# A change to a kernel

A Trainium2 kernel in raw Bass. Each change is traced through the code before it is run; then its result is given, and at the end why.

## The inputs

From the reference program:

~~~python
D_MODEL = 1024
BATCH = 1
SEQ = 256
DEPTH = 2
GRID_W = 64
CTX_LEN = 256
NA_HEAD_DIM = 64
NA_HEADS = (D_MODEL // 2) // NA_HEAD_DIM
NA_WIDTH = NA_HEADS * NA_HEAD_DIM
NA_KH = 8
NA_KW = 16
ML_HEAD_DIM = 128
ML_HEADS = (D_MODEL // 2) // ML_HEAD_DIM
ML_WIDTH = ML_HEADS * ML_HEAD_DIM
ML_CHUNK = 128
ML_GATE_CAP = 15.0
AB_IN_WIDTH = 3 * NA_WIDTH + 4 * ML_WIDTH + 4 * ML_HEADS
RW_HEAD_DIM = 64
RW_HEADS = D_MODEL // RW_HEAD_DIM
RW_DECAY_LORA = 64
RW_AAA_LORA = 64
RW_GATE_LORA = 160
RW_GN_EPS = 64e-5
D_FF = 4 * D_MODEL
ROPE_BASE = 10000.0
NORM_EPS = 1e-6
N_EVEN = (DEPTH + 1) // 2
N_ODD = DEPTH // 2
BLOCK = 128
D_FF_2 = 2816
EPS = 1e-6
SB_HEADS = 8
SB_HEAD_DIM = 64
SB_WIDTH = SB_HEADS * SB_HEAD_DIM
SG_GROUPS = 8
SG_GROUP_DIM = 64
SG_WIDTH = SG_GROUPS * SG_GROUP_DIM
SG_CHUNK = 128
EVEN_IN = 3 * SB_WIDTH + 2 * SG_WIDTH
EVEN_MIX = SB_WIDTH + SG_WIDTH
MLA_HEADS = 16
MLA_NOPE = 64
MLA_ROPE = 32
MLA_QK = MLA_NOPE + MLA_ROPE
MLA_V = 64
MLA_Q_LORA = 512
def setup_inputs(seed=0):
    out = dict(first_inputs(seed))
    for name, value in second_inputs(seed + 1).items():
        if name != "x":
            out[name + "_2"] = value
    return out
def setup_inputs(seed=0):
    import zlib
    import numpy as np
    out = dict(_drawn_inputs(seed))
    spreads = {}
    factors = {'na_q_norm': 8.0,
     'na_k_norm': 8.0,
     'na_rpb': 8.0,
     'ml_head_norm': 8.0,
     'rw_w1': 8.0,
     'rw_w2': 8.0,
     'rw_a0': 7.715,
     'rw_lnx_w': 6.427,
     'rw_lnx_b': 8.0,
     'ffn_pre_norm_2': 5.851,
     'mix_norm_2': 4.069,
     'sgu_ln_gain_2': 8.0,
     'sgu_ln_bias_2': 8.0,
     'mla_q_lora_gain_2': 8.0,
     'mla_kv_lora_gain_2': 8.0,
     'mla_q_gain_2': 8.0,
     'mla_k_gain_2': 8.0,
     'xmem_norm_2': 8.0,
     'xmem_mem_norm_2': 8.0,
     'xmem_q_gain_2': 8.0,
     'xmem_k_gain_2': 8.0,
     'ffn_post_norm_2': 7.003}
    for name, (base, spread) in spreads.items():
        noise = np.random.default_rng([zlib.crc32(name.encode()), seed]).standard_normal(out[name].shape)
        drawn = base * np.exp(spread * noise) if base else spread * noise
        out[name] = jnp.asarray(drawn.astype(out[name].dtype))
    for name, factor in factors.items():
        out[name] = (out[name] * factor).astype(out[name].dtype)
    return out
~~~

## The kernel

This version passes the check below. Parts that the changes do not touch are left out, as marked.

~~~python
from contextlib import ExitStack
import numpy as np
import concourse.bass as bass
from concourse import mybir
ALU = mybir.AluOpType
ACT = mybir.ActivationFunctionType
F32 = mybir.dt.float32
F32R = mybir.dt.float32r
I32 = mybir.dt.int32
AX = mybir.AxisListType
P = 128
T = 256
D = 1024
# ... lines 14 to 23 left out
def constant_blocks():
# ... lines 25 to 46 left out
        before = s64 > t64 if z == 0 else s64 < t64
        blocks[f"ab{z}"] = np.concatenate([before & same, before & wide & ~same, before & ~wide], axis=1)
    sel = np.zeros((P, 4, P))
    for h in range(4):
        sel[h, h] = 1.0
# ... lines 52 to 81 left out
    def wait_ge(self, sem, value):
        if self.passed.get(sem.name, 0) < value:
            self.eng.wait_ge(sem, value)
            self.passed[sem.name] = value
def bidir_dual_stack(nc, a, out, scratch_mod, scratch_rpb, noted):
    const_at, n_const = constant_columns()
    with ExitStack() as ctx:
# ... lines 89 to 95 left out
        def stage(side, name):
            stages[side.name] = name
# ... lines 98 to 102 left out
        def up(side, event=None):
            name = f"{stages[side.name]}_by_{side.name}"
            own[side.name] = (add(name, 1, event), count[name])
            return own[side.name][0], 1
        def landing(event):
            return add("landed_" + str(event).replace(" ", "_"), 16, ("dma", event))
        def latest(side):
            return own[side.name]
        def when(event):
            if noted is None:
                return sem("uncounted"), 1
            name, value = noted[event]
            return sem(name), value
        def also(event, same):
            now[event] = now[same]
        def bank(b, tile):
            last, tiles[b] = tiles.get(b), tile
            return (sem("setup_by_pe"), 0) if last is None else when(("read", last))
        x = sb("x", [P, 2, D])
        cx = sb("cx", [P, 2, D])
        sc2 = sb("sc2", [P, 3, 512])
# ... lines 124 to 128 left out
        stat = sb("stat", [P, 256])
# ... lines 130 to 133 left out
        with ExitStack() as same_place:
            hT = same_place.enter_context(nc.sbuf_tensor("hT", [P, KT, 2 * T], F32))
            ring = same_place.enter_context(nc.sbuf_tensor("ring", [P, RING, SLAB], F32))
            arena = same_place.enter_context(nc.sbuf_tensor("arena", [P, ARENA], F32))
            sc = same_place.enter_context(nc.sbuf_tensor("sc", [P, 6, 512], F32))
# ... lines 139 to 142 left out
        psum = ctx.enter_context(nc.psum_tensor("psum", [P, 8, 512], F32))
        def cst(name, n=P):
            at, w = const_at[name]
            return const[0:n, at:at + w]
# ... lines 147 to 154 left out
        ident = cst("ident")
# ... lines 156 to 302 left out
                            ins.then_inc(*up(pe, (name, "full", n, tiles[t])))
                    if k0 + nk == kt:
                        ins.then_inc(*up(pe, (name, "full", n, tiles[1])))
# ... lines 306 to 325 left out
        def norm_pool(pool, key):
# ... lines 327 to 329 left out
            nc.gpsimd.tensor_scalar(s[:, 2:4], s[:, 0:2], 1.0 / D, EPS, ALU.mult, ALU.add).then_inc(*up(pool))
# ... lines 331 to 379 left out
        def squares_act(act, key, name, n, t):
# ... lines 381 to 383 left out
            nc.scalar.activation(sc[:, 4 + n, :], norm_tile(key, t)[:, 512 * n:512 * n + 512], ACT.Square,
                                 scale=D ** -0.5, accum_out=s[:, 2 * t + n:2 * t + n + 1]).then_inc(*up(act, (key, "squares", n, t)))
# ... lines 386 to 514 left out
        def first_mod_dve(dve):
# ... lines 516 to 520 left out
            def modulated(k):
                dve.wait_ge(*when(("read", ("L0a", k // 2))))
                dve.wait_ge(*when(("read", ("C0a", k // 2))))
                for v in range(2):
                    h = hT[:, k, 256 * v:256 * v + 256]
                    shift = mcol(0, v, 0)
                    nc.vector.tensor_scalar(h, h, plus1[v][:, k:k + 1], shift[:, k:k + 1], ALU.mult, ALU.add)\
                        .then_inc(*up(dve, ("first", k) if v else None))
            def low_x(k):
                dve.wait_ge(*when(("first high", k)))
                nc.vector.tensor_tensor(hT_parts[:, k, :], hT[:, k, :], ab_high_x.bitcast(F32)[:, k, :], ALU.subtract)\
                    .then_inc(*up(dve, ("first", "low", k)))
# ... lines 533 to 537 left out
        def first_high_act(act):
            stage(act, "norm")
            for k in range(KT):
                act.wait_ge(*when(("first", k)))
                nc.scalar.copy(ab_high_x[:, k, :], hT[:, k, :]).then_inc(*up(act, ("first high", k)))
# ... lines 543 to 565 left out
                            ins.then_inc(*up(pe, (name, "full", n // 512, tile)))
                    if k0 + nk == kt:
                        ins.then_inc(*up(pe, (name, "full", n // 512, tiles[-1])))
# ... lines 569 to 585 left out
        def const_sp(sp):
            n = const_at["headones"][0]
            nc.sync.dma_start(const[:, n:], a["const"][:, n:])\
                .then_inc(landing("const rest"), 16)
# ... lines 590 to 618 left out
        def bias_pool(pool):
# ... lines 620 to 625 left out
            for r in range(4):
                qt, r2 = divmod(r, 2)
                nc.gpsimd.dma_start(nab[64 * r2:64 * r2 + 64, qt, :, :, :].rearrange("p a b c -> p (a b) c"), bass.AP(tensor=scratch_rpb.tensor, offset=(3 - r) * 8 * 64 * 127 + 63,
                                  ap=[[126, 64], [64 * 127, 32], [1, 64]]))\
                    .then_inc(landing("bias"), 16)
            pool.wait_ge(*when(("dma", "bias")))
            pool.wait_ge(*when(("dma", "const rest")))
            nc.gpsimd.tensor_tensor(
                nab.rearrange("p a b c d -> p (a b c) d"),
                nab.rearrange("p a b c d -> p (a b c) d"),
                cst("window_add").unsqueeze(1).to_broadcast([P, 64, 64]), ALU.add).then_inc(*up(pool, "bias ready"))
            pool.wait_ge(*latest(pool))
        def setup_pe(pe):
            pe.wait_ge(*when(("dma", "const")))
            for i, (rows, ev) in enumerate(((ROWS_A, "vec_a"), (ROWS_B, "vec_b"))):
# ... lines 641 to 643 left out
                nc.tensor.transpose(psum[:, i, 0:n], sc[0:n, i, 0:P], ident[0:n, 0:n]).then_inc(*up(pe, ("vec", "turned", i)))
# ... lines 645 to 648 left out
                nc.vector.tensor_copy(col[:, 0:n], psum[:, i, 0:n]).then_inc(*up(dve, ("read", ("vec", i))))
# ... lines 650 to 702 left out
        def ada_sum_pe(pe, part, b):
            stage(pe, "ada")
            layer, n0, ns, base = ADA_PARTS[part]
            pe.wait_ge(*bank(b, ("sum", part)))
            nc.tensor.matmul(psum[0:2 * ns, b, :], cst("fold")[:, 0:2 * ns], ada_groups, start=True, stop=True)\
                .then_inc(*up(pe, ("sum full", part)))
        def ada_sum_act(act, part, b):
            stage(act, "ada")
            layer, n0, ns, base = ADA_PARTS[part]
            act.wait_ge(*when(("sum full", part)))
            nc.scalar.copy(adab[base:base + 2 * ns, :], psum[0:2 * ns, b, :]).then_inc(*up(act, ("read", ("sum", part))))
# ... lines 714 to 723 left out
        def ada_store_pool(pool, part):
            stage(pool, "ada")
            layer, n0, ns, base = ADA_PARTS[part]
            pool.wait_ge(*when(("read", ("sum", part))))
# ... lines 728 to 741 left out
        kb = area(8192, 4, 512)
# ... lines 743 to 783 left out
        def ab_in_pe(pe):
            stage(pe, "ab")
            for i, n in enumerate(AB_ORDER):
                for h in range(1 if n == 7 else 2):
# ... lines 788 to 799 left out
                    for k in range(4 * h, 4 * h + 4):
                        if i == 0:
                            pe.wait_ge(*when(("first", "low", k)))
# ... lines 803 to 883 left out
        def qk_turn_act(act):
            stage(act, "qk")
            for i in (6, 7):
                at = ROWS_A["na_q"] + i % 2
                act.wait_ge(*when(("qk", "turned", i)))
                nc.scalar.activation((qaT, kaT)[i % 2][:, :, P * (i // 2):P * (i // 2) + P],
                                     psum[:, 4 + i % 4, :].rearrange("p (f t) -> p f t", f=4),
                                     ACT.Copy, scale=colA[:, at:at + 1]).then_inc(*up(act, ("read", ("qkT", i))))
# ... lines 892 to 914 left out
        def att_pe(pe, key, units, needs=(), queue=None, each=0, every=1):
# ... lines 916 to 944 left out
            for step, i in unit_tick(len(units), scores, None, turn, values):
                step(i)
                if queue is not None and step is values and i % every == every - 1:
                    fill(pe, queue, each)
        def att_dve(dve, key, units, scale, probs=True, after_first=(), mem_after={}, rows=None):
            stage(dve, "att")
            def maximum(i):
# ... lines 952 to 959 left out
                if u["bias"] is None:
                    nc.vector.tensor_reduce(m, b[:, 0:n], AX.X, ALU.max, negate=True).then_inc(*up(dve))
                    dve.wait_ge(*latest(dve))
                    nc.vector.tensor_scalar(nm, m, u.get("scale", scale), None, ALU.mult).then_inc(*up(dve, (key, "max", i)))
                    dve.wait_ge(*latest(dve))
                else:
# ... lines 966 to 968 left out
                    for w, bias in u["bias"]:
                        if bias is None:
                            ins = nc.vector.tensor_scalar(s[:, at:at + w], b[:, at:at + w], scale, None, ALU.mult)
                        else:
                            o, y = s[:, at:at + w], b[:, at:at + w]
                            if len(bias.shape) == 3:
                                o, y = (v.rearrange("p (a b) -> p a b", b=bias.shape[2]) for v in (o, y))
                            ins = nc.vector.scalar_tensor_tensor(o, y, scale, bias, ALU.mult, ALU.add)
# ... lines 977 to 981 left out
            def normalise(i):
# ... lines 983 to 986 left out
                nc.vector.reciprocal(ri, rs).then_inc(*up(dve))
# ... lines 988 to 990 left out
                nc.vector.tensor_scalar(sc2[:, i % 2, 0:n], sc[:, 2 + i % 2, 0:n], ri, None, ALU.mult).then_inc(*up(dve, (key, "probs", i)))
                dve.wait_ge(*latest(dve))
            for step, i in unit_tick(len(units), maximum, normalise):
                step(i)
                if step is normalise and i in mem_after:
                    mem_out_dve(dve, 1, mem_after[i])
                    stage(dve, "att")
                if step is normalise and rows is not None and i in (5, 7):
                    out_low_dve(dve, rows, i - 5, 2)
            if rows is not None:
                for k in (4, 6):
                    out_low_dve(dve, rows, k, 2)
        def att_act(act, key, units, scale, needs=(), rows=None):
# ... lines 1004 to 1006 left out
            def exponent(i):
# ... lines 1008 to 1013 left out
                src = psum[:, i % 2, 0:n] if u["bias"] is None else sc[:, i % 2, 0:n]
                nc.scalar.activation(sc[:, 2 + i % 2, 0:n], src, ACT.Exp, bias=nm,
                                            scale=u.get("scale", scale) if u["bias"] is None else 1.0,
                                            accum_out=stat[:, 104 + i % 4:105 + i % 4]).then_inc(*up(act, (key, "exp", i)))
                if u["bias"] is None:
                    also(("read", (key, "s", i)), (key, "exp", i))
            def out(i):
                att_out(act, key, units, i)
                if rows is not None and i % 2:
# ... lines 1023 to 1042 left out
        def out_low_dve(dve, name, k, n=1):
# ... lines 1044 to 1046 left out
            nc.vector.tensor_tensor(hT_parts[:, k:k + n, 0:256], hT[:, k:k + n, 0:256],
                                    out_high.bitcast(F32)[:, k:k + n, :], ALU.subtract)\
# ... lines 1049 to 1060 left out
        def na_units():
            us = []
            for h in range(8):
                for qt in range(2):
                    r, f = head_rows(h), h // 2
                    us.append(dict(keys=512, qk=[(qaT[r, f, P * qt:P * qt + P], kaT[r, f, :])],
                                   bias=[(256, nab[:, qt, :, h, :]), (256, None)],
# ... lines 1068 to 1070 left out
        def ctx_units():
            us = []
            for h in range(8):
                for qt in range(2):
                    r, f = head_rows(h), h // 2
                    us.append(dict(keys=256, qk=[(qaT[r, f, 256 + P * qt:256 + P * qt + P], kaT[r, f, 256:512])],
                                   bias=None, v=[(lambda k, h=h: va[:, 2 + k, 64 * h:64 * h + 64], r.start)],
                                   dst=[hT[r, f, 256 + P * qt:256 + P * qt + P]]))
            return us
        na, cxa = na_units(), ctx_units()
        R0 = 14352
        gi = area(R0, 2, 512)
        gl = area(R0 + 1024, 2, 512)
        gb = area(R0 + 2048, 2, 512)
        gm = area(R0 + 3072, 2, 512)
# ... lines 1086 to 1091 stand in the diff
        qbT = area(0, 4, 512)
        kbT = area(2048, 4, 512)
        mlc = sc2[:, 2, 0:128].rearrange("p (q z t h) -> p q z t h", q=4, z=2, t=4)
        dec = sc2[:, 2, 128:160].rearrange("p (h z t) -> p h z t", h=4, z=2)
        hs = area(4096, 4, 4, 128)
        mlW = sc[:, 0:2, :]
        mlK = sc[:, 2:4, :]
        mlX = sc[:, 4, :]
        mlC = sc2[:, 0:2, 0:129]
        mlY = sc2[:, 0:2, 256:385]
        rope_t = sc2
        ORDER = ((2, 3, 0, 1), (3, 2, 1, 0))
        def gates_act(act):
# ... lines 1105 to 1108 left out
            for g in range(4):
                rows = slice(32 * g, 32 * g + 4)
                nc.scalar.activation(capped[g], psum[rows, 4, :], ACT.Tanh, bias=stat[rows, 204:205],
                                            scale=1 / 15.0).then_inc(*up(act, ("read", "gates") if g == 3 else None))
                act.wait_ge(*latest(act))
        def softplus_act(act):
# ... lines 1115 to 1118 left out
            for z in range(2):
                nc.scalar.activation(gl[0:4, z, :], capped[2 * z + 1], ACT.Exp, scale=-15.0).then_inc(*up(act))
                act.wait_ge(*latest(act))
            nc.scalar.activation(gl[0:4], gl[0:4], ACT.Ln, bias=1.0).then_inc(*up(act, "softplus f"))
# ... lines 1123 to 1132 left out
        def decay_dve(dve):
            stage(dve, "decay")
            dve.wait_ge(*when("softplus f"))
            nc.vector.memset(mlD[0:4, 0, 0:128], 0.0).then_inc(*up(dve))
# ... lines 1137 to 1139 left out
            for z in range(2):
                for t in range(4):
                    s = slice(P * t, P * t + P)
                    nc.vector.tensor_tensor_scan(scan_view(gb[0:4, z, s], z), mlD[0:4, 0, 0:128],
                                                        scan_view(gl[0:4, z, s], z), 0.0, ALU.add, ALU.subtract).then_inc(*up(dve))
                    dve.wait_ge(*latest(dve))
            for z in range(2):
                nc.vector.scalar_tensor_tensor(gi[0:4, z, :], capped[2 * z], 15.0, gb[0:4, z, :],
                                                      ALU.mult, ALU.subtract).then_inc(*up(dve))
                dve.wait_ge(*latest(dve))
            for j in range(4):
                for z in range(2):
                    t = ORDER[z][j]
                    s = slice(P * t, P * t + P)
                    last = P * t + (127 if z == 0 else 0)
                    g = scan_view(gi[0:4, z, s], z)
                    m0 = mst[0:4, z, j:j + 1]
                    nc.vector.tensor_tensor_scan(scan_view(gm[0:4, z, s], z), g, g, m0, ALU.max, ALU.max).then_inc(*up(dve))
                    dve.wait_ge(*latest(dve))
                    nc.vector.tensor_tensor(mst[0:4, z, j + 1:j + 2], gb[0:4, z, last:last + 1],
                                                   gm[0:4, z, last:last + 1], ALU.add).then_inc(*up(dve))
                    dve.wait_ge(*latest(dve))
                    nc.vector.tensor_scalar(gw[0:4, z, s], gi[0:4, z, s], gm[0:4, z, last:last + 1], None,
                                                   ALU.subtract).then_inc(*up(dve))
                    dve.wait_ge(*latest(dve))
# ... lines 1165 to 1170 stand in the diff
            act.wait_ge(*when("exponents"))
            nc.scalar.activation(gw[0:4], gw[0:4], ACT.Exp).then_inc(*up(act))
            act.wait_ge(*latest(act))
            nc.scalar.activation(gv[0:4], gv[0:4], ACT.Exp, scale=-1.0).then_inc(*up(act))
            act.wait_ge(*latest(act))
            nc.scalar.activation(ge[0:4], ge[0:4], ACT.Exp, scale=-1.0).then_inc(*up(act, "gate rows"))
            act.wait_ge(*latest(act))
        def decay_pe(pe):
            stage(pe, "decay")
            pe.wait_ge(*when("gate rows"))
            pe.wait_ge(*bank(1, "gate columns"))
            for q, src in enumerate((gi, gw, gv, ge)):
                for z in range(2):
                    for t in range(4):
                        at = 32 * q + 16 * z + 4 * t
                        nc.tensor.transpose(psum[:, 1, at:at + 4], src[0:4, z, P * t:P * t + P], ident[0:4, 0:4])
            sel = cst("select4").rearrange("p (h m) -> p h m", h=4)
            for h in range(4):
                for z in range(2):
                    rows = gv[0:4, z, :].rearrange("p (t s) -> p t s", s=P)[:, :, (127 if z == 0 else 0)]
                    at = 128 + 8 * h + 4 * z
                    ins = nc.tensor.matmul(psum[:, 1, at:at + 4], sel[0:4, h, :], rows, start=True, stop=True)
            ins.then_inc(*up(pe, "gate columns full"))
# ... lines 1194 to 1199 stand in the diff
            for event in [("read", ("ab_in", n, t)) for n in (3, 4) for t in range(2)]:
                pool.wait_ge(*when(event))
            for t in range(4):
                pool.wait_ge(*when(("ab_in", "full", 6, t)))
            for y in (qb, kb):
                for t in range(2):
                    v = y[:, t, :].rearrange("p (h c u f) -> p h c u f", h=4, c=2, u=2)
                    c = cst("cos2d")[:, 64 * t:64 * t + 64].rearrange("p (c f) -> p c f", c=2)
                    s = cst("sin2d")[:, 64 * t:64 * t + 64].rearrange("p (c f) -> p c f", c=2)
                    tmp = [hT[:, 4 + j, 0:256].rearrange("p (h c f) -> p h c f", h=4, c=2) for j in range(4)]
                    for c_ in range(2):
                        for j, (half_, w) in enumerate(((0, c), (1, s), (0, s), (1, c))):
                            nc.gpsimd.tensor_tensor(tmp[j][:, :, c_, :], v[:, :, c_, half_, :],
                                                           w[:, c_, :].unsqueeze(1).to_broadcast([P, 4, 32]), ALU.mult).then_inc(*up(pool))
                            pool.wait_ge(*latest(pool))
                        nc.gpsimd.tensor_tensor(v[:, :, c_, 0, :], tmp[0][:, :, c_, :], tmp[1][:, :, c_, :],
                                                       ALU.subtract).then_inc(*up(pool))
# ... lines 1217 to 1222 left out
        def mlT_pe(pe):
# ... lines 1224 to 1227 left out
            for i in range(8):
                pe.wait_ge(*bank(4 + i % 4, ("mlT", i)))
                for h in range(4):
                    ins = nc.tensor.transpose(psum[:, 4 + i % 4, P * h:P * h + P],
                                              (qb, kb)[i % 2][:, i // 2, P * h:P * h + P], ident)
                ins.then_inc(*up(pe, ("mlT", "full", i)))
        def mlT_act(act):
            stage(act, "mlT")
            act.wait_ge(*when(("qk", "turned", 7)))
            act.wait_ge(*when(("ada", "full", 1)))
            for i in range(8):
# ... lines 1239 to 1259 stand in the diff
                        i = 4 * h + j
                        b = 4 + z + 2 * (j % 2)
                        s = slice(P * t, P * t + P)
# ... lines 1263 to 1361 stand in the diff
                nc.vector.tensor_tensor(sc[:, t % 2, :].rearrange("p (h d) -> p h d", h=4), hs[:, t], hs[:, t],
                                               ALU.mult).then_inc(*up(dve))
                dve.wait_ge(*latest(dve))
                nc.vector.tensor_reduce(stat[:, 16 + 4 * t:20 + 4 * t],
                                               sc[:, t % 2, :].rearrange("p (h d) -> p h d", h=4), AX.X, ALU.add).then_inc(*up(dve, ("merge", "squares")))
                dve.wait_ge(*latest(dve))
            dve.wait_ge(*when(("merge", "rstd")))
            for t in range(4):
                nc.vector.tensor_tensor(hs[:, t], hs[:, t],
                                               stat[:, 16 + 4 * t:20 + 4 * t].unsqueeze(2).to_broadcast([P, 4, P]), ALU.mult).then_inc(*up(dve))
                dve.wait_ge(*latest(dve))
                nc.vector.tensor_tensor(hs[:, t], hs[:, t], so[:, t, :].rearrange("p (h d) -> p h d", h=4),
                                               ALU.mult).then_inc(*up(dve, ("merge", "gated", t)))
                dve.wait_ge(*latest(dve))
            for t in range(4):
                dve.wait_ge(*when(("merge high", t)))
                for h in range(4):
                    at = ROWS_A["head_norm"] + h
                    nc.vector.scalar_tensor_tensor(hT_parts[:, 4 + h, P * t:P * t + P], psum[:, t, P * h:P * h + P],
                                                   colA[:, at:at + 1], cat_high[1].bitcast(F32)[:, h, P * t:P * t + P],
                                                   ALU.mult, ALU.subtract).then_inc(*up(dve, ("merge low", t)))
                also(("read", ("merge", t)), ("merge low", t))
        def merge_act(act):
            stage(act, "merge")
            for t in range(4):
                act.wait_ge(*when(("merge", "turned", t)))
                for h in range(4):
                    at = ROWS_A["head_norm"] + h
                    nc.scalar.activation(cat_high[1][:, h, P * t:P * t + P], psum[:, t, P * h:P * h + P], ACT.Copy,
# ... lines 1391 to 1398 left out
        def merge_pe(pe):
            stage(pe, "merge")
            for t in range(4):
                pe.wait_ge(*when(("merge", "gated", t)))
                pe.wait_ge(*bank(t, ("merge", t)))
                for h in range(4):
                    ins = nc.tensor.transpose(psum[:, t, P * h:P * h + P], hs[:, t, h, :], ident)
# ... lines 1406 to 1415 left out
        def gated_row_dve(dve, name, n, t, b, gates):
# ... lines 1417 to 1419 left out
            tmp = sc2[:, 0, :]
            nc.vector.tensor_tensor(tmp, psum[:, b, :], gates[t // 2][:, 512 * n:512 * n + 512], ALU.mult).then_inc(*up(dve, ("read", (name, n, t))))
# ... lines 1422 to 1428 left out
        def cat_high_act(act):
            stage(act, "cat")
            act.wait_ge(*when(("mlT", "full", 7)))
            nc.scalar.copy(cat_high[0], hT[:, 0:4, :]).then_inc(*up(act, "cat high"))
        def cat_low_dve(dve, k):
            stage(dve, "cat")
            dve.wait_ge(*when("cat high"))
            nc.vector.tensor_tensor(hT_parts[:, k, :], hT[:, k, :], cat_high[0].bitcast(F32)[:, k, :], ALU.subtract)\
# ... lines 1437 to 1439 left out
        def ab_out_high_act(act, n, h):
            stage(act, "ab_out split")
            act.wait_ge(*when(("slab", slab_at[("ab_out", n, 0)])))
            act.wait_ge(*when("gate columns full"))
            if (n, h) == (1, 0):
                act.wait_ge(*when(("ml", "M full", 3, 1)))
            if (n, h) == (1, 1):
                act.wait_ge(*when(("ml", "W", 3, 1)))
            nc.scalar.copy(ab_out_high[n, h], ab_out_half(raw_view, n, h)).then_inc(*up(act, ("ab_out high", n, h)))
        def ab_out_low_dve(dve, n, h):
            stage(dve, "ab_out split")
            dve.wait_ge(*when(("ab_out high", n, h)))
            nc.vector.tensor_tensor(ab_out_half(low_view, n, h), ab_out_half(raw_view, n, h),
                                    ab_out_high[n, h].bitcast(F32), ALU.subtract).then_inc(*up(dve, ("ab_out low", n, h)))
# ... lines 1454 to 1633 left out
        WALK = ((4, 5, 6, 7, 0, 1, 2, 3), (7, 6, 5, 4, 3, 2, 1, 0))
# ... lines 1635 to 1665 left out
        def mix_dve(dve):
            h = hTf.rearrange("p (g t) -> p g t", t=256)
            def shift(half):
# ... lines 1669 to 1676 left out
                nc.vector.scalar_tensor_tensor(ss, ss, 0.5, hh, ALU.mult, ALU.subtract).then_inc(*up(dve))
# ... lines 1678 to 1784 left out
        def proj_act(act):
            for i, m in enumerate(MIXES):
                stage(act, "proj")
                if m in "wa":
                    act.wait_ge(*when(((m + "1", 0, 0), "full", 0)))
                    act.wait_ge(*when(("C1a", "normed", 1)))
                    nc.scalar.activation({"w": t_w, "a": t_a}[m], psum[:, 0, :],
                                                ACT.Tanh if m == "w" else ACT.Copy).then_inc(*up(act, ("read", ((m + "1", 0, 0), 0))))
# ... lines 1793 to 1817 left out
        INV_STEPS = (
# ... lines 1819 to 1882 left out
        def prep_act(act, f, tick):
# ... lines 1884 to 1897 left out
            if tick in (-3, -2):
                act.wait_ge(*latest(act))
                for v in tmp_[tick + 3][0:2]:
                    nc.scalar.activation(v, v, ACT.Ln, bias=cst("ones")[:, 0:1]).then_inc(*up(act))
# ... lines 1902 to 1909 left out
            if tick == 2:
                nc.scalar.activation(sq, sq, ACT.Exp, scale=-0.5, bias=epsc[:, 1:2]).then_inc(*up(act, ("kk rnorm", f)))
# ... lines 1912 to 1915 left out
            if tick in (4, 7):
# ... lines 1917 to 1919 left out
                nc.scalar.activation(t[3], t[3], ACT.Exp, scale=KAPPA).then_inc(*up(act, ("decays", f, z)))
        def prep_dve(dve, f, tick):
# ... lines 1922 to 1946 left out
            if tick in (2, 5):
# ... lines 1948 to 1950 left out
                nc.vector.tensor_tensor(t[2], t[3], t[0], ALU.subtract).then_inc(*up(dve, ("decay sums", f, z)))
# ... lines 1952 to 1965 left out
            if tick == 8:
                dve.wait_ge(*when(("keys", f, 1)))
                nc.vector.tensor_tensor(c4, Kh[f % 2][0][:, 0:256], Kh[f % 2][1][:, 0:256], ALU.add)\
                    .then_inc(*up(dve, ("key sum", f)))
            if tick == 9:
                dve.wait_ge(*when(("key sum", f)))
# ... lines 1972 to 1977 left out
            if tick in (10, 15):
# ... lines 1979 to 1981 left out
                dve.wait_ge(*when(("decays", f, z)))
# ... lines 1983 to 1990 left out
            if tick in (12, 17):
                z = tick // 17
                t = tmp_[z]
                last = 63 if z == 0 else 0
# ... lines 1995 to 2016 left out
        def near_dve(dve, f, tick):
# ... lines 2018 to 2020 left out
            if tick in NEAR_TICK:
# ... lines 2022 to 2024 left out
                nc.vector.tensor_tensor(B[1][z], ab, blocks_of(cst(f"ab{z}")[:, 0:64]), ALU.mult)\
                    .then_inc(*up(dve, ("near", "masked", f, z)))
# ... lines 2027 to 2029 left out
            if tick - 1 in NEAR_TICK:
                z = NEAR_TICK.index(tick - 1)
                dve.wait_ge(*when(("near", "masked", f, z)))
                nc.vector.transpose(flat(B[0][z]), flat(B[1][z])).then_inc(*up(dve, ("near", "turned", f, z)))
        def near_pool(pool, f, tick):
# ... lines 2035 to 2039 left out
            nc.gpsimd.tensor_tensor(B[4][z], B[0][z], blocks_of(cst("eye64")), ALU.add).then_inc(*up(pool, ("inv start", f, z)))
        def flat(v):
            return v.rearrange("p c t -> p (c t)")
        def inv_pe(pe, f, tick):
# ... lines 2044 to 2046 left out
            for i, z in inv_at(tick):
                _, left, right, dst, add = INV_STEPS[i]
# ... lines 2049 to 2075 left out
        def inv_dve(dve, f, tick):
# ... lines 2077 to 2079 left out
            for i, z in inv_at(tick):
                _, left, right, dst, add = INV_STEPS[i]
# ... lines 2082 to 2123 left out
        def walk_pe(pe, f, hop):
# ... lines 2125 to 2130 left out
            for z in range(2):
                c, S = WALK[z][i], St[z][i % 2]
                if part == 0:
                    t = walk_tile(z, 0)
                    pe.wait_ge(*bank(("W", z), ("W", f, i, z)))
                    pe.wait_ge(*when(("read", ("gram", f, z, c))))
                    if i:
                        pe.wait_ge(*when(("S", f, i, z)))
# ... lines 2139 to 2144 left out
                    ins.then_inc(*up(pe, ("W", "full", f, i, z)))
                if part == 1:
# ... lines 2147 to 2150 left out
                    pe.wait_ge(*when(("W", "out", f, i, z)))
# ... lines 2152 to 2155 left out
                if part == 2:
                    pe.wait_ge(*when(("U", "out", f, i, z)))
                    if i < 7:
                        t = walk_tile(z, 2)
                        pe.wait_ge(*bank(("S", z), ("S psum", f, i, z)))
# ... lines 2161 to 2164 left out
                        ins.then_inc(*up(pe, ("S", "full", f, i, z)))
            for z in range(2):
                c, S = WALK[z][i], St[z][i % 2]
# ... lines 2168 to 2178 left out
        def walk_act(act, f, hop):
# ... lines 2180 to 2183 left out
            if part == 0 and i not in (0, 7):
                for z in range(2):
                    c = WALK[z][i]
                    act.wait_ge(*when(("S", f, i, z)))
                    nc.scalar.activation(Sd[z], St[z][i % 2], ACT.Copy, scale=PC[f % 3][z][:, c:c + 1])\
                        .then_inc(*up(act, ("S decayed", f, i, z)))
            for z in range(2):
                if part == 0:
                    act.wait_ge(*when(("W", "full", f, i, z)))
                    nc.scalar.copy(Wt[z], walk_tile(z, 0)).then_inc(*up(act, ("W", "out", f, i, z)))
# ... lines 2194 to 2201 left out
        def walk_dve(dve, f, hop):
# ... lines 2203 to 2206 left out
            for z in range(2):
                c = WALK[z][i]
                dve.wait_ge(*when(("S", "full", f, i, z)))
                if i == 0:
                    ins = nc.vector.tensor_scalar(St[z][1], walk_tile(z, 2), PC[f % 3][z][:, c:c + 1], None, ALU.mult)
                else:
                    dve.wait_ge(*when(("S decayed", f, i, z)))
                    ins = nc.vector.scalar_tensor_tensor(St[z][(i + 1) % 2], walk_tile(z, 2), PC[f % 3][z][:, c:c + 1],
                                                         Sd[z], ALU.mult, ALU.add)
                ins.then_inc(*up(dve, ("S", f, i + 1, z)))
                also(("read", ("S psum", f, i, z)), ("S", f, i + 1, z))
        def walk_y(dve, f, i):
# ... lines 2219 to 2221 left out
            for z in range(2):
                c = WALK[z][i]
                first = (z == 0) == (c < 2)
# ... lines 2225 to 2309 left out
                nc.vector.tensor_tensor(o, o, psum[:, 4, 256:512], ALU.add).then_inc(*up(dve, ("read", ("y", f))))
# ... lines 2311 to 2360 left out
        def add_rows_dve(dve, name, banks, scale, split=(), norm=None):
# ... lines 2362 to 2414 left out
        def swiglu_dve(dve, key, following=(), norm=None):
            names = ffn_slabs(key)
            low_slabs(dve, names[len(AHEAD[key]):2])
            for n in range(11):
# ... lines 2419 to 2428 left out
                nc.vector.tensor_tensor(low, t, high.bitcast(F32), ALU.subtract).then_inc(*up(dve, (key, "hidden", n)))
# ... lines 2430 to 2445 left out
        def even_pool(pool):
# ... lines 2447 to 2450 left out
            nc.gpsimd.dma_start(e_bias, a["sgu_ln_bias_2"][0].partition_broadcast(P))\
                .then_inc(landing("ln bias"), 16)
# ... lines 2453 to 2487 left out
        def even_in_act(act):
# ... lines 2489 to 2498 left out
            for i, n in enumerate((2, 3, 4)):
                stage(act, "even")
                for t in range(2):
                    act.wait_ge(*when(("sbg_in", "full", n, t)))
                    nc.scalar.activation((ev, eu, eg)[i][:, t, :], psum[:, 4 + (2 * i + t) % 4, :],
                                                ACT.Copy if n == 2 else ACT.Gelu_apprx_tanh).then_inc(*up(act, ("read", ("sbg_in", n, t))))
                high_act(act, (sbg_slabs[4:] + memory_slabs)[i])
        def even_gate_dve(dve):
# ... lines 2507 to 2513 left out
            for b in range(2):
                dve.wait_ge(*when(("ewT", "full", b)))
                nc.vector.tensor_tensor(ewT[:, 4 * b:4 * b + 4, :],
                                               psum[:, b, :].rearrange("p (g t) -> p g t", g=4),
                                               cst("st_fwd").unsqueeze(1).to_broadcast([P, 4, P]), ALU.mult).then_inc(*up(dve, ("read", ("ewT", b))))
# ... lines 2519 to 2522 left out
            dve.wait_ge(*when(("dma", "ln bias")))
# ... lines 2524 to 2528 left out
            for t in range(2):
                nc.vector.tensor_scalar(eg[:, t, :], eg[:, t, :], m[:, t:t + 1], None, ALU.subtract).then_inc(*up(dve))
# ... lines 2531 to 2612 left out
        def stick_dve(dve):
# ... lines 2614 to 2617 left out
            for i in range(16):
# ... lines 2619 to 2621 left out
                nc.vector.tensor_tensor(stay[:, d], stay[:, d], cst("st_fwd"), ALU.max).then_inc(*up(dve))
# ... lines 2623 to 2663 left out
        def rstd_pool(pool, v, width, before, event, eps=EPS):
# ... lines 2665 to 2836 left out
        for h in range(16):
            for qt in range(2):
                r, f = head_rows(h), h // 2
                mla_units.append(dict(keys=P * (qt + 1),
                                      qk=[(mqT[0:96, h, P * qt:P * qt + P], mkT[0:96, h, 0:P * (qt + 1)])],
                                      bias=[(P, None)] * qt + [(P, cst("causal_add"))],
# ... lines 2843 to 2900 left out
            nc.vector.tensor_copy(xvm[l][:, i, n, :], psum[:, 6 + i, 256:512]).then_inc(*up(dve, ("read", (f"xkv{l}", n, i))))
# ... lines 2902 to 2936 left out
                    nc.vector.tensor_scalar(dst, src, colB[:, at:at + 1], None, ALU.mult).then_inc(*up(dve, ("read", (f"xT{l}", i))))
# ... lines 2938 to 3391 left out
~~~

## The check

Each version is built for the chip and then run in the instruction-level simulator with its race detector on. The run must end, and the outputs must be finite and agree with the reference within bounds. A version can fail by a data race, a semaphore race, a deadlock, NaN or inf, wrong values, a read of memory that it has not written, or a refusal by the build. The simulator fills memory that was never written with NaN and refuses most reads of bytes that still belong to an earlier tile.

## Change 1, to the kernel above

~~~diff
--- before.py
+++ after.py
@@ -1086,6 +1086,7 @@
         gw = area(R0 + 4096, 2, 512)
         gv = area(R0 + 5120, 2, 512)
         ge = area(R0 + 6144, 2, 512)
+        gw2 = gl
         mlD = area(R0 + 7168, 2, 512)
         capped = [v[p:p + 4] for v in (area(22544, 512), sc2[:, 2, :]) for p in (0, 32)]
         mst = stat[:, 112:128].rearrange("p (z s) -> p z s", z=2)
@@ -1165,6 +1166,7 @@
                     nc.vector.tensor_scalar(gv[0:4, z, s], gm[0:4, z, s], m0, None, ALU.subtract).then_inc(*up(dve))
                     dve.wait_ge(*latest(dve))
             nc.vector.tensor_tensor(ge[0:4], gb[0:4], gm[0:4], ALU.add).then_inc(*up(dve, "exponents"))
+            nc.vector.tensor_scalar(gw2[0:4], gm[0:4], -1.0, None, ALU.mult).then_inc(*up(dve, "maxima negated"))
             dve.wait_ge(*latest(dve))
         def decay_act(act):
             stage(act, "decay")
@@ -1194,6 +1196,8 @@
         def decay_out_dve(dve):
             dve.wait_ge(*when("gate columns full"))
             nc.vector.tensor_copy(sc2[:, 2, 0:160], psum[:, 1, 0:160]).then_inc(*up(dve, ("read", "gate columns")))
+            dve.wait_ge(*latest(dve))
+            nc.vector.tensor_scalar(sc2[:, 2, 0:32], sc2[:, 2, 0:32], -1.0, None, ALU.mult).then_inc(*up(dve, "minus i"))
             dve.wait_ge(*latest(dve))
         def rope_pool(pool):
             stage(pool, "rope")
@@ -1239,21 +1243,29 @@
                 act.wait_ge(*when(("mlT", "full", i)))
                 nc.scalar.copy((qbT, kbT)[i % 2][:, :, P * (i // 2):P * (i // 2) + P],
                                       psum[:, 4 + i % 4, :].rearrange("p (f t) -> p f t", f=4)).then_inc(*up(act, ("read", ("mlT", i))))
+        def ml_scores_pe(pe, h):
+            pe.wait_ge(*bank(1, ("ml", "S", h)))
+            for t in range(4):
+                ins = nc.tensor.matmul(psum[:, 1, P * t:P * t + P], kbT[:, h, P * t:P * t + P],
+                                       qbT[:, h, P * t:P * t + P], start=True, stop=True)
+            ins.then_inc(*up(pe, ("ml", "S full", h)))
+            sel = cst("select4").rearrange("p (h m) -> p h m", h=4)
+            masked = ((cst("causal_add"), ident), (ident, cst("causal_add")))
+            pe.wait_ge(*when("maxima negated"))
+            for z in range(2):
+                left, right = masked[z]
+                pe.wait_ge(*bank(2 + z, ("ml", "M", h, z)))
+                nc.tensor.matmul(psum[:, 2 + z, :], sel[0:4, h, :], gw2[0:4, z, :], start=True, stop=False)
+                nc.tensor.matmul(psum[:, 2 + z, :].rearrange("p (t s) -> p t s", t=4), left,
+                                 right.unsqueeze(1).to_broadcast([P, 4, P]), start=False, stop=True)\
+                    .then_inc(*up(pe, ("ml", "M full", h, z)))
         def ml_pe(pe, queue):
             stage(pe, "ml")
             pe.wait_ge(*when(("read", ("mlT", 7))))
             pe.wait_ge(*when("v ones"))
-            sel = cst("select4").rearrange("p (h m) -> p h m", h=4)
+            ml_scores_pe(pe, 0)
             for h in range(4):
-                pe.wait_ge(*bank(1, ("ml", "S", h)))
-                for t in range(4):
-                    ins = nc.tensor.matmul(psum[:, 1, P * t:P * t + P], kbT[:, h, P * t:P * t + P],
-                                           qbT[:, h, P * t:P * t + P], start=True, stop=True)
-                ins.then_inc(*up(pe, ("ml", "S full", h)))
                 fill(pe, queue, 1)
-                for z in range(2):
-                    pe.wait_ge(*bank(2 + z, ("ml", "M", h, z)))
-                    nc.tensor.matmul(psum[:, 2 + z, :], sel[0:4, h, :], gm[0:4, z, :], start=True, stop=True).then_inc(*up(pe, ("ml", "M full", h, z)))
                 for j in range(4):
                     for z in range(2):
                         t = ORDER[z][j]
@@ -1263,99 +1275,113 @@
                         pe.wait_ge(*bank(b, ("ml", "P", i, z)))
                         if j == 0:
                             pe.wait_ge(*when(("ml", "W", h, z)))
-                            pe.wait_ge(*when(("ml", "K", h, z)))
+                        pe.wait_ge(*when(("ml", "K", i, z)))
                         nc.tensor.matmul(psum[:, b, 0:129], mlW[:, z, s], vb[:, t, h, :], start=True, stop=True)
                         nc.tensor.matmul(psum[:, b, 258:387], mlK[:, z, s], vb[:, t, h, :], start=True, stop=True)
                         pe.wait_ge(*when(("ml", "state", i, z)))
                         nc.tensor.matmul(psum[:, b, 129:258], qbT[:, h, s], mlC[:, z, :], start=True, stop=True).then_inc(*up(pe, ("ml", "P full", i, z)))
                         if z:
                             fill(pe, queue, 1)
+                    if j == 1 and h < 3:
+                        ml_scores_pe(pe, h + 1)
         def ml_act(act):
             stage(act, "ml")
-            for h in range(4):
+            def decays(h):
                 for z in range(2):
-                    act.wait_ge(*when(("ml", "D", h, z)))
+                    act.wait_ge(*when(("ml", "M full", h, z)))
+                    if h:
+                        act.wait_ge(*when(("ml", "W", h - 1, z)))
+                    for t in range(4):
+                        nc.scalar.activation(mlD[:, z, P * t:P * t + P], psum[:, 2 + z, P * t:P * t + P], ACT.Relu,
+                                             bias=mlc[:, 0, z, t, h:h + 1], scale=-1.0).then_inc(*up(act, ("ml", "D", h, z)))
+                    also(("read", ("ml", "M", h, z)), ("ml", "D", h, z))
+                    act.wait_ge(*latest(act))
                     nc.scalar.activation(mlD[:, z, :], mlD[:, z, :], ACT.Exp, scale=-1.0).then_inc(*up(act, ("ml", "E", h, z)))
                     act.wait_ge(*latest(act))
-                if h == 0:
-                    cat_high_act(act)
-                    stage(act, "ml")
-            for half_ in range(2):
-                ab_out_high_act(act, 0, half_)
+            act.wait_ge(*when("minus i"))
+            decays(0)
+            cat_high_act(act)
+            stage(act, "ml")
+            for h in range(4):
+                for j in range(4):
+                    for z in range(2):
+                        t, i, b = ORDER[z][j], 4 * h + j, 4 + z + 2 * (j % 2)
+                        act.wait_ge(*when(("ml", "P full", i, z)))
+                        if j < 3:
+                            act.wait_ge(*when(("ml", "state", i + 1, z)))
+                        if (i, z) >= (1, 0):
+                            act.wait_ge(*when(("ml", "sum", i - 1, z)))
+                        nc.scalar.activation(mlY[:, z, :], psum[:, b, 129:258], ACT.Copy, scale=mlc[:, 2, z, t, h:h + 1])\
+                            .then_inc(*up(act, ("ml", "inter", i, z)))
+                        act.wait_ge(*latest(act))
+                        nc.scalar.activation(stat[:, 130 + z:131 + z], psum[:, b, 128:129], ACT.Abs, bias=mlY[:, z, 128:129])\
+                            .then_inc(*up(act, ("ml", "size", i, z)))
+                    if j == 2 and h < 3:
+                        decays(h + 1)
+                    if h == 3 and j < 2:
+                        ab_out_high_act(act, 0, j)
+                        stage(act, "ml")
         def ml_pool(pool):
             stage(pool, "ml")
             pool.wait_ge(*when("v ones"))
             pool.wait_ge(*when(("read", "gate columns")))
             pool.wait_ge(*when(("roped", 1)))
-            for h in range(4):
+            for i in range(16):
+                h, j = divmod(i, 4)
                 for z in range(2):
+                    t = ORDER[z][j]
                     if h:
-                        pool.wait_ge(*when(("ml", "P full", 4 * h - 1, z)))
-                    for t in range(4):
-                        nc.gpsimd.tensor_scalar(mlK[:, z, P * t:P * t + P], kb[:, t, P * h:P * h + P],
-                                                        mlc[:, 1, z, t, h:h + 1], None, ALU.mult).then_inc(*up(pool, ("ml", "K", h, z)))
-                        pool.wait_ge(*latest(pool))
+                        pool.wait_ge(*when(("ml", "P full", i - 4, z)))
+                    nc.gpsimd.tensor_scalar(mlK[:, z, P * t:P * t + P], kb[:, t, P * h:P * h + P],
+                                            mlc[:, 1, z, t, h:h + 1], None, ALU.mult).then_inc(*up(pool, ("ml", "K", i, z)))
         def ml_dve(dve):
             stage(dve, "ml")
-            mask = (cst("st_fwd"), cst("st_bwd"))
+            def rest(i, z):
+                h, j = divmod(i, 4)
+                t, b = ORDER[z][j], 4 + z + 2 * (j % 2)
+                y, den = mlY[:, z, 0:128], stat[:, 128 + z:129 + z]
+                dve.wait_ge(*when(("ml", "size", i, z)))
+                nc.vector.tensor_tensor(y, psum[:, b, 0:128], y, ALU.add).then_inc(*up(dve, ("read", ("ml", "P", i, z))))
+                nc.vector.tensor_scalar(den, stat[:, 130 + z:131 + z], mlc[:, 3, z, t, h:h + 1], None, ALU.max)\
+                    .then_inc(*up(dve))
+                dve.wait_ge(*latest(dve))
+                nc.vector.reciprocal(den, den).then_inc(*up(dve))
+                dve.wait_ge(*latest(dve))
+                seen_first = ORDER[0].index(t) < ORDER[1].index(t) or (ORDER[0].index(t) == ORDER[1].index(t))
+                if (z == 0) == seen_first:
+                    nc.vector.tensor_scalar(hs[:, t, h, :], y, den, None, ALU.mult).then_inc(*up(dve, ("ml", "sum", i, z)))
+                else:
+                    nc.vector.scalar_tensor_tensor(hs[:, t, h, :], y, den, hs[:, t, h, :],
+                                                   ALU.mult, ALU.add).then_inc(*up(dve, ("ml", "sum", i, z)))
+            last = None
             for h in range(4):
-                for z in range(2):
-                    dve.wait_ge(*when(("ml", "M full", h, z)))
-                    for t in range(4):
-                        nc.vector.tensor_scalar(mlD[:, z, P * t:P * t + P], psum[:, 2 + z, P * t:P * t + P],
-                                                       mlc[:, 0, z, t, h:h + 1], 0.0, ALU.subtract, ALU.max).then_inc(*up(dve, ("ml", "D", h, z)))
-                    also(("read", ("ml", "M", h, z)), ("ml", "D", h, z))
                 for z in range(2):
                     dve.wait_ge(*when(("ml", "E", h, z)))
                     dve.wait_ge(*when(("ml", "S full", h)))
                     if h:
                         dve.wait_ge(*when(("ml", "P full", 4 * h - 1, z)))
-                    nc.vector.tensor_tensor(mlD[:, z, :].rearrange("p (t s) -> p t s", t=4),
-                                                   mlD[:, z, :].rearrange("p (t s) -> p t s", t=4),
-                                                   mask[z].unsqueeze(1).to_broadcast([P, 4, P]), ALU.mult).then_inc(*up(dve))
-                    dve.wait_ge(*latest(dve))
                     nc.vector.tensor_tensor(mlW[:, z, :], psum[:, 1, :], mlD[:, z, :], ALU.mult).then_inc(*up(dve, ("ml", "W", h, z)))
-                    dve.wait_ge(*latest(dve))
                     nc.vector.memset(mlC[:, z, :], 0.0).then_inc(*up(dve, ("ml", "state", 4 * h, z)))
                     dve.wait_ge(*latest(dve))
                 also(("read", ("ml", "S", h)), ("ml", "W", h, 1))
                 for j in range(4):
                     for z in range(2):
-                        t = ORDER[z][j]
-                        i = 4 * h + j
-                        b = 4 + z + 2 * (j % 2)
+                        t, i, b = ORDER[z][j], 4 * h + j, 4 + z + 2 * (j % 2)
                         if h == 3 and z == 0 and j >= 2:
                             ab_out_low_dve(dve, 0, j - 2)
                             stage(dve, "ml")
-                        y, den = mlY[:, z, :], stat[:, 128 + z:129 + z]
                         dve.wait_ge(*when(("ml", "P full", i, z)))
                         if j < 3:
                             nc.vector.scalar_tensor_tensor(mlC[:, z, :], mlC[:, z, :], dec[:, h, z, t:t + 1],
-                                                                  psum[:, b, 258:387], ALU.mult, ALU.add).then_inc(*up(dve, ("ml", "state", i + 1, z)))
-                            dve.wait_ge(*latest(dve))
-                        nc.vector.tensor_scalar(y, psum[:, b, 129:258], mlc[:, 2, z, t, h:h + 1], None, ALU.mult).then_inc(*up(dve))
-                        dve.wait_ge(*latest(dve))
-                        nc.vector.tensor_tensor(y, psum[:, b, 0:129], y, ALU.add).then_inc(*up(dve, ("read", ("ml", "P", i, z))))
-                        dve.wait_ge(*latest(dve))
-                        nc.vector.tensor_scalar(den, y[:, 128:129], -1.0, mlc[:, 3, z, t, h:h + 1],
-                                                       ALU.mult, ALU.max).then_inc(*up(dve))
-                        dve.wait_ge(*latest(dve))
-                        nc.vector.tensor_tensor(den, den, y[:, 128:129], ALU.max).then_inc(*up(dve))
-                        dve.wait_ge(*latest(dve))
-                        nc.vector.reciprocal(den, den).then_inc(*up(dve))
-                        dve.wait_ge(*latest(dve))
-                        seen_first = ORDER[0].index(t) < ORDER[1].index(t) or (ORDER[0].index(t) == ORDER[1].index(t))
-                        first = (z == 0) if seen_first else (z == 1)
-                        if first:
-                            nc.vector.tensor_scalar(hs[:, t, h, :], y[:, 0:128], den, None, ALU.mult).then_inc(*up(dve))
-                            dve.wait_ge(*latest(dve))
-                        else:
-                            nc.vector.scalar_tensor_tensor(hs[:, t, h, :], y[:, 0:128], den, hs[:, t, h, :],
-                                                                  ALU.mult, ALU.add).then_inc(*up(dve, ("ml", "h", i, z)))
-                            dve.wait_ge(*latest(dve))
+                                                           psum[:, b, 258:387], ALU.mult, ALU.add).then_inc(*up(dve, ("ml", "state", i + 1, z)))
+                        if last is not None:
+                            rest(*last)
+                        last = (i, z)
                 for k in ((0,), (1, 2), (3,), ())[h]:
                     cat_low_dve(dve, k)
                 stage(dve, "ml")
+            rest(*last)
+            dve.wait_ge(*latest(dve))
         def merge_dve(dve):
             stage(dve, "merge")
             for t in range(4):
~~~

### Trace

1. Hunks in order.
 - `gw2 = gl`: a second name for arena columns R0+1024 to R0+2048.
 - `decay_dve`: adds `gw2 = -gm` on partitions 0:4, event "maxima negated".
 - `decay_out_dve`: after the bank 1 copy, negates `sc2[:, 2, 0:32]`, event "minus i".
 - `ml_scores_pe`: S in bank 1, M in banks 2 and 3, with a second accumulating matmul adding a mask; called for head 0 up front and for head h+1 after j = 1.
 - `ml_pe`: K wait now per (i, z).
 - `ml_act`: takes over D, and forms `mlY` and `stat[:, 130:132]`.
 - `ml_pool`: one `mlK` slice per (i, z).
 - `ml_dve`: drops D, the mask and the inter product; `rest` runs one iteration late.

2. Does `gw2` destroy a live `gl`? The printed reads of `gl` are ACT's in-place Ln, for which `decay_dve` waits through `when("softplus f")`, and the scans in `decay_dve`, each followed by `dve.wait_ge(*latest(dve))`. The new write is behind all of them. `decay_act` touches gw, gv and ge only. The write covers `[0:4]` of both z and all 512 columns, which is exactly what `gw2[0:4, z, :]` feeds to PE, behind `when("maxima negated")`.

3. May `ab_out_high[0, *]` overwrite `gw2` while PE still reads it? Its printed waits are the slab and "gate columns full", so the order must come from ACT's program. ACT calls it at h == 3, j = 0 and 1. `decays(3)` ran at h == 2, j == 2 and waited `("ml", "M full", 3, z)` for both z. All reads of `gw2` are complete by then, whatever the placement. Before the change the same call followed E(3,1), which had the same implication.

4. Signs and mask. Column index is 32q+16z+4t+h, so q = 0 is columns 0:32, and after the negation `mlc[:, 0]` is -i. Pool reads q = 1, so its wait on ("read", "gate columns") need not include the negation. The copy and the in-place negation have a `latest` wait between them. ACT computes Relu(-psum - i) with psum = -m + mask, which is max(m - i - mask, 0), then exp of the negative. With mask 0 this is the old D.

5. Mask orientation. `causal_add` serves MLA as [query, key]. The S output has keys on partitions (`kbT` stationary). For z = 0, left = causal_add and right = ident gives causal_add transposed: large negative where key > query. For z = 1 the product is causal_add itself, masking where column (query) > partition (key). These are the forward and backward triangles. The magnitude of the constant is in left-out lines; any large finite negative gives exp = 0.

6. Accumulation. The first M matmul has `start=True` over bank 2+z, all 512 columns and M = 128; the Trainium skill's PSUM page says that clears the bank's bits and sets them for the written columns. The next has `start=False` over the same 512 columns, so it adds. No other matmul enters that bank between them. Both are fp32, and the moving operand is 4 x 128 = 512 columns through a zero step.

7. Is `causal_add` loaded before PE reads it? If it lies in "const rest", Pool waits that DMA before "bias ready". The link through NA attention to PE is in left-out lines, so this stays a small uncertainty.

8. PE at head boundary: `ml_scores_pe(1)` after i = 1. Bank 1 needs read S(0) = W(0,1), and P(0,1) had already waited for it. Banks 2 and 3 need D(0,z), the last of four increments, which precedes E(0,z) and W(0,z). No cycle.

9. P tiles. i = 2, z = 0 goes to bank 4 and needs the read of (0,0), done in `rest(0,0)` at DVE trip (0,1). i = 2, z = 1 goes to bank 5 and needs `rest(0,1)` at trip (1,0), after P full (1,0), which PE has already issued. Across heads, i = 5, z = 1 needs `rest(3,1)`, run at trip (4,0). P(4,0) needs W(1,0), for which DVE needs E(1,0); ACT made that after (2,1). The chain advances.

10. ACT against DVE. ACT at (i,z) waits P full, state(i+1,z) when j < 3, and sum(i-1,z). Sum(i-1,1) is made at DVE trip (i,0), in `rest`, which itself waits size(i-1,1). At the last trip, (15,1) waits sum(14,1) from trip (15,0); the final `rest(15,1)` then waits size(15,1). No cycle appears. At h = 3, DVE trip (14,0) waits ab_out high (0,0), issued by ACT after (12,1), which needs only DVE trips through (12,1). That closes too.

11. PSUM conflicts in banks 4 to 7. ACT reads after DVE's state read, because of the state wait; for j = 3 there is no state read. `rest` reads after "size", ACT's last read. The PE rewrite waits DVE's "read" event, later than all three. Banks 2 and 3 have ACT alone reading, and D frees them.

12. SBUF without the removed waits. `mlC[z]`: update i+1 follows P full(i+1,z), whose matmul waited state(i+1,z), so both RAW and WAR are ordered. `mlY[z]`: ACT rewrites only after sum(i-1,z). `den` is rewritten after size(i,z), which implies sum(i-1,z). `hs`, t = 3: z = 1 writes at j = 0, z = 0 accumulates at j = 1 in `rest(1,0)`; its `latest` waits after `den` and the reciprocal cover sum(0,1). DVE same-engine RAW therefore has a semaphore each time, as the VectorE page demands.

13. `mlD`: Relu for head h+1 waits W(h,z), its last reader; Exp follows a `latest`. `inter` and `size` have a `latest` between them as well. `|y|` then max with `mlc3` equals the old max of -y, y and `mlc3`.

14. `mlK`: slice t is rewritten at i after P full(i-4,z). i-4 has the same j and z, hence the same t. PE waits K(i,z) every trip, including j > 0, so no early read of sc arises.

15. Legality: Copy with an AP scale and Exp with an AP bias already occur; Relu and Abs are listed functions or filler in every table set per the ScalarE page. All outputs are SBUF fp32, and Pool has no PSUM operand.

16. Two remainders lie in left-out lines: whether `stat` columns 130 and 131 have another live user, and whether a `fill` item in head 3 depends on ACT work placed after `ml_act`, which now ends later. Fill counts are unchanged at five per head, and no printed line shows such a dependency.

17. No fault follows from printed lines. The riskiest new access is ACT reading banks 4 to 7 between DVE's two reads; `act.wait_ge(*when(("ml", "state", i + 1, z)))` and `dve.wait_ge(*when(("ml", "size", i, z)))` close it. The forecast is a pass, with a residual chance of a hang or race through the unseen queue and constants.

Verdict before the run: it passes the check (chance of passing: 80 in 100).

### Result

The version passed the check.

## Why change 1 passed

A near version failed with a data race:

~~~text
RaceCondition: Single-core race (core 0)
READ(arena) without proper synchronization with prior op WRITE(arena) which is DVE instruction #460, but this READ is only synchronized with DVE instructions through #459.
[cut]
~~~

From that version to this one:

~~~diff
--- before.py
+++ after.py
@@ -1382,4 +1382,5 @@
                 stage(dve, "ml")
             rest(*last)
+            dve.wait_ge(*latest(dve))
         def merge_dve(dve):
             stage(dve, "merge")
~~~

The likeliest break was the hand-over from `ml_dve` to `merge_dve`. `rest` runs one trip late, so the final call `rest(*last)`, with i = 15 and z = 1, comes after the loops. `ORDER[1][3]` is 0 and h is 3, so that call ends by writing `hs[:, 0, 3, :]`, and `rest` has no wait after that write. The first `merge_dve` instruction at t = 0 multiplies `hs[:, t]` by itself and so reads the block just written; `hs` is `area(4096, 4, 4, 128)`. In the earlier code both branches writing `hs` were followed by `dve.wait_ge(*latest(dve))`; here the single line after `rest(*last)` does that work.

The near version lacks only that line. Its message reports a read of `arena` ordered after DVE #459 but not after the write, #460. The likely pair is the merge square and the last `hs` write. #459 would be the reciprocal, after which `rest` does wait. The part of the message shown does not name the reader.

The deciding rule is the Trainium skill's VectorE page: the DRAIN does not make a same-engine read-after-write safe; this pair needs a wait or an explicit drain between them. The message agrees. Stale values on a chip: not run.

The trace in hindsight. Step 12 came nearest with "DVE same-engine RAW therefore has a semaphore each time". That holds, but it was tested only inside the loops, and for `hs` only at t = 3. The last `hs` write, read next by `merge_dve`, was never examined, and step 17 put the main risk in banks 4 to 7. Steps 9 to 11 recount correctly, and they close the real cycle and bank risks. Step 3 allowed for any placement of `ab_out_high`, and steps 7 and 16 rested on left-out lines. The pass settles the hang, load-order and `stat` doubts for the simulator only.

To carry over. When a Vector loop is changed to run its tail one trip late and loses its trailing waits, check the final flushed call against the first instruction of the next routine on that engine: a read of what it wrote needs a wait or an explicit drain.
